# Start of the token-projection phase: constants set-up moved inside it, first loads issued from the scalar queue, spatial-weight transposes placed later on the tensor engine

A Trainium2 kernel in raw Bass, reviewed for correctness before it was run.

## The reference

~~~python
import jax, jax.numpy as jnp
from jax import lax
import numpy as np
D_MODEL = 1024
BATCH = 1
SEQ = 2048
DEPTH = 1
DEC_BATCH = 8
DEC_SEQ = 4
PAST_LEN = 2048
PAGE_SIZE = 128
PLE_DIM = 256
N_HEADS_SB = 8
HEAD_DIM_SB = 64
D_SB = N_HEADS_SB * HEAD_DIM_SB
N_GROUPS_MLP = 8
GROUP_DIM_MLP = 64
D_MLP = N_GROUPS_MLP * GROUP_DIM_MLP
D_MIX = D_SB + D_MLP
D_IN = 3 * D_SB + 2 * D_MLP
CHUNK = 128
Q_BLOCK = 128
D_FF = 2816
CONV_W = 3
EPS = 1e-6
SB_BIAS_INIT = -7.0
kernel_name = "hymba_stickbreak_chunkmlp_convffn_ple_step"
def rmsnorm(x, g):
    xf = x.astype(jnp.float32)
    xf = xf * lax.rsqrt(jnp.mean(xf * xf, axis=-1, keepdims=True) + EPS)
    return (xf * g.astype(jnp.float32)).astype(x.dtype)
def split_projection(hn, w_in):
    z = hn @ w_in
    q, k, v, u, vm = jnp.split(z, [D_SB, 2 * D_SB, 3 * D_SB, 3 * D_SB + D_MLP], axis=-1)
    heads = lambda t: t.reshape(t.shape[:-1] + (N_HEADS_SB, HEAD_DIM_SB))
    return heads(q), heads(k), heads(v), jax.nn.gelu(u), jax.nn.gelu(vm)
def stick_breaking(q, k, v, sb_bias, q_pos, k_pos):
    z = jnp.einsum('bqhd,bkhd->bhqk', q.astype(jnp.float32), k.astype(jnp.float32)) * (HEAD_DIM_SB ** -0.5)
    z = z + sb_bias.astype(jnp.float32)[None, :, None, None]
    mask = k_pos[None, :] < q_pos[:, None]
    log_1mb = jnp.where(mask, jax.nn.log_sigmoid(-z), 0.0)
    suffix = lax.cumsum(log_1mb, axis=3, reverse=True) - log_1mb
    a = jnp.where(mask, jnp.exp(jax.nn.log_sigmoid(z) + suffix), 0.0)
    o = jnp.einsum('bhqk,bkhd->bqhd', a, v.astype(jnp.float32))
    return o.astype(v.dtype)
def sb_prompt(q, k, v, sb_bias):
    b, s, h, d = q.shape
    nb = s // Q_BLOCK
    qb = jnp.moveaxis(q.reshape(b, nb, Q_BLOCK, h, d), 1, 0)
    k_pos = jnp.arange(s, dtype=jnp.int32)
    def block(args):
        q_blk, i = args
        q_pos = i * Q_BLOCK + jnp.arange(Q_BLOCK, dtype=jnp.int32)
        return stick_breaking(q_blk, k, v, sb_bias, q_pos, k_pos)
    ob = lax.map(block, (qb, jnp.arange(nb, dtype=jnp.int32)))
    return jnp.moveaxis(ob, 0, 1).reshape(b, s, h * d)
def causal_spatial_weights(w_s):
    return w_s * jnp.tril(jnp.ones((CHUNK, CHUNK), w_s.dtype))
def chunk_mlp_prompt(u, vm, w_s, b_s):
    b, s, _ = vm.shape
    vc = vm.reshape(b, s // CHUNK, CHUNK, N_GROUPS_MLP, GROUP_DIM_MLP)
    mixed = jnp.einsum('gts,bcsgd->bctgd', causal_spatial_weights(w_s), vc)
    mixed = mixed + jnp.swapaxes(b_s, 0, 1)[:, :, None]
    return u * mixed.reshape(b, s, D_MLP)
def chunk_mlp_sample(u, vm, w_s, b_s):
    b, t, _ = vm.shape
    vc = vm.reshape(b, t, N_GROUPS_MLP, GROUP_DIM_MLP)
    w = causal_spatial_weights(w_s)[:, :t, :t]
    mixed = jnp.einsum('gts,bsgd->btgd', w, vc) + jnp.swapaxes(b_s[:, :t], 0, 1)[:, :, None]
    return u * mixed.reshape(b, t, D_MLP)
def mix_merge(o_sb, o_mlp, gn_sb, gn_mlp, w_out):
    return jnp.concatenate([rmsnorm(o_sb, gn_sb), rmsnorm(o_mlp, gn_mlp)], axis=-1) @ w_out
def conv_ffn(hn, prefix, w_up, conv_w, conv_b, w_down):
    gate, up = jnp.split(hn @ w_up, 2, axis=-1)
    t = gate.shape[1]
    gp = jnp.concatenate([prefix.astype(gate.dtype), gate], axis=1)
    conv = conv_b
    for j in range(CONV_W):
        conv = conv + conv_w[j] * gp[:, j:j + t]
    y = (jax.nn.gelu(conv) * up) @ w_down
    return y, gp[:, gp.shape[1] - (CONV_W - 1):]
def per_layer_embedding(h, p_i, g, w_gate, w_proj):
    gate = jax.nn.sigmoid(rmsnorm(h, g) @ w_gate)
    return h + gate * (p_i @ w_proj)
def setup_inputs(seed: int = 0) -> dict:
    key = jax.random.key(seed)
    ks = jax.random.split(key, 28)
    f32 = jnp.float32
    nrm = lambda k, shape, scale: jax.random.normal(k, shape, f32) * scale
    n_pages = PAST_LEN // PAGE_SIZE
    n_used = DEC_BATCH * n_pages
    n_phys = n_used + n_used // 4
    page_table = jax.random.permutation(ks[0], n_phys)[:n_used].reshape(DEC_BATCH, n_pages).astype(jnp.int32)
    return {
        "x_prompt": nrm(ks[1], (BATCH, SEQ, D_MODEL), 1.0),
        "x_sample": nrm(ks[2], (DEC_BATCH, DEC_SEQ, D_MODEL), 1.0),
        "cache_k": nrm(ks[3], (DEPTH, n_phys, PAGE_SIZE, N_HEADS_SB, HEAD_DIM_SB), 1.0),
        "cache_v": nrm(ks[4], (DEPTH, n_phys, PAGE_SIZE, N_HEADS_SB, HEAD_DIM_SB), 1.0),
        "state_conv": nrm(ks[5], (DEPTH, DEC_BATCH, CONV_W - 1, D_FF), 1.0),
        "page_table": page_table,
        "p_prompt": nrm(ks[6], (DEPTH, BATCH, SEQ, PLE_DIM), 1.0),
        "p_sample": nrm(ks[7], (DEPTH, DEC_BATCH, DEC_SEQ, PLE_DIM), 1.0),
        "norm_mix_g": 1.0 + nrm(ks[8], (DEPTH, D_MODEL), 0.1),
        "w_in": nrm(ks[9], (DEPTH, D_MODEL, D_IN), D_MODEL ** -0.5),
        "sb_bias": SB_BIAS_INIT + nrm(ks[24], (DEPTH, N_HEADS_SB), 0.5),
        "gn_sb": 1.0 + nrm(ks[10], (DEPTH, D_SB), 0.1),
        "gn_mlp": 1.0 + nrm(ks[11], (DEPTH, D_MLP), 0.1),
        "w_spatial": nrm(ks[12], (DEPTH, N_GROUPS_MLP, CHUNK, CHUNK), CHUNK ** -0.5),
        "b_spatial": 1.0 + nrm(ks[13], (DEPTH, N_GROUPS_MLP, CHUNK), 0.1),
        "w_out": nrm(ks[14], (DEPTH, D_MIX, D_MODEL), D_MIX ** -0.5),
        "norm_ffn_g": 1.0 + nrm(ks[15], (DEPTH, D_MODEL), 0.1),
        "w_up": nrm(ks[16], (DEPTH, D_MODEL, 2 * D_FF), D_MODEL ** -0.5),
        "conv_w": nrm(ks[17], (DEPTH, CONV_W, D_FF), CONV_W ** -0.5),
        "conv_b": nrm(ks[18], (DEPTH, D_FF), 0.02),
        "w_down": nrm(ks[19], (DEPTH, D_FF, D_MODEL), D_FF ** -0.5),
        "norm_ple_g": 1.0 + nrm(ks[20], (DEPTH, D_MODEL), 0.1),
        "w_ple_gate": nrm(ks[21], (DEPTH, D_MODEL, D_MODEL), D_MODEL ** -0.5),
        "w_ple_proj": nrm(ks[22], (DEPTH, PLE_DIM, D_MODEL), PLE_DIM ** -0.5),
        "final_norm_g": 1.0 + nrm(ks[23], (D_MODEL,), 0.1),
    }
def reference(x_prompt, x_sample, cache_k, cache_v, state_conv, page_table, p_prompt, p_sample,
              norm_mix_g, w_in, sb_bias, gn_sb, gn_mlp, w_spatial, b_spatial, w_out,
              norm_ffn_g, w_up, conv_w, conv_b, w_down,
              norm_ple_g, w_ple_gate, w_ple_proj, final_norm_g):
    n_pages = page_table.shape[1]
    past = n_pages * PAGE_SIZE
    bp = x_prompt.shape[0]
    dec_b, dec_t = x_sample.shape[0], x_sample.shape[1]
    q_pos_s = past + jnp.arange(dec_t, dtype=jnp.int32)
    k_pos_s = jnp.arange(past + dec_t, dtype=jnp.int32)
    hp, hs = x_prompt, x_sample
    kp_l, vp_l, ks_l, vs_l, cp_l, cs_l, ms_l = [], [], [], [], [], [], []
    for i in range(DEPTH):
        q, k, v, u, vm = split_projection(rmsnorm(hp, norm_mix_g[i]), w_in[i])
        o_sb = sb_prompt(q, k, v, sb_bias[i])
        o_mlp = chunk_mlp_prompt(u, vm, w_spatial[i], b_spatial[i])
        hp = hp + mix_merge(o_sb, o_mlp, gn_sb[i], gn_mlp[i], w_out[i])
        zero_prefix = jnp.zeros((bp, CONV_W - 1, D_FF), hp.dtype)
        y, conv_p = conv_ffn(rmsnorm(hp, norm_ffn_g[i]), zero_prefix, w_up[i], conv_w[i], conv_b[i], w_down[i])
        hp = hp + y
        hp = per_layer_embedding(hp, p_prompt[i], norm_ple_g[i], w_ple_gate[i], w_ple_proj[i])
        kp_l.append(k); vp_l.append(v); cp_l.append(conv_p)
        q, k, v, u, vm = split_projection(rmsnorm(hs, norm_mix_g[i]), w_in[i])
        k_past = cache_k[i][page_table].reshape(dec_b, past, N_HEADS_SB, HEAD_DIM_SB)
        v_past = cache_v[i][page_table].reshape(dec_b, past, N_HEADS_SB, HEAD_DIM_SB)
        k_all = jnp.concatenate([k_past, k.astype(k_past.dtype)], axis=1)
        v_all = jnp.concatenate([v_past, v.astype(v_past.dtype)], axis=1)
        o_sb = stick_breaking(q, k_all, v_all, sb_bias[i], q_pos_s, k_pos_s).reshape(dec_b, dec_t, D_SB)
        o_mlp = chunk_mlp_sample(u, vm, w_spatial[i], b_spatial[i])
        hs = hs + mix_merge(o_sb.astype(hs.dtype), o_mlp, gn_sb[i], gn_mlp[i], w_out[i])
        y, conv_s = conv_ffn(rmsnorm(hs, norm_ffn_g[i]), state_conv[i], w_up[i], conv_w[i], conv_b[i], w_down[i])
        hs = hs + y
        hs = per_layer_embedding(hs, p_sample[i], norm_ple_g[i], w_ple_gate[i], w_ple_proj[i])
        ks_l.append(k); vs_l.append(v); cs_l.append(conv_s); ms_l.append(vm)
    y_prompt = rmsnorm(hp, final_norm_g)
    y_sample = rmsnorm(hs, final_norm_g)
    k_prompt = jnp.stack(kp_l)
    v_prompt = jnp.stack(vp_l)
    k_sample = jnp.stack(ks_l)
    v_sample = jnp.stack(vs_l)
    conv_prompt = jnp.stack(cp_l)
    conv_sample = jnp.stack(cs_l)
    mlp_v_sample = jnp.stack(ms_l)
    return (y_prompt, y_sample, k_prompt, v_prompt, k_sample, v_sample, conv_prompt, conv_sample, mlp_v_sample)
_drawn_inputs = setup_inputs
def setup_inputs(seed=0):
    import zlib
    import numpy as np
    out = dict(_drawn_inputs(seed))
    spreads = {}
    factors = {'conv_b': 7.062, 'norm_ple_g': 4.627}
    for name, (base, spread) in spreads.items():
        noise = np.random.default_rng([zlib.crc32(name.encode()), seed]).standard_normal(out[name].shape)
        drawn = base * np.exp(spread * noise) if base else spread * noise
        out[name] = __import__('jax').numpy.asarray(drawn.astype(out[name].dtype))
    for name, factor in factors.items():
        out[name] = (out[name] * factor).astype(out[name].dtype)
    return out
~~~

## The kernel before

This version passed the check below.

Parts that the change does not touch are left out, as marked.

~~~python
from contextlib import ExitStack
import concourse.bass as bass
from concourse import mybir
F32 = mybir.dt.float32
F32R = mybir.dt.float32r
I32 = mybir.dt.int32
ALU = mybir.AluOpType
ACT = mybir.ActivationFunctionType
AX = mybir.AxisListType
P = 128
BANK = 512
EPS = 1e-6
CHUNK_COLS = 512
class Alloc:
    def __init__(self, nc, ctx, phase):
        self.nc, self.ctx, self.phase, self.sems = nc, ctx, phase, []
    def sb(self, name, shape, dt=F32):
        return self.ctx.enter_context(self.nc.sbuf_tensor(f"{self.phase}_{name}", shape, dt))
    def bank(self, name, shape=(P, BANK)):
        return self.ctx.enter_context(self.nc.psum_tensor(f"{self.phase}_{name}", list(shape), F32))
    def sem(self, name):
        self.sems.append(self.nc.alloc_semaphore(name=f"{self.phase}_{name}"))
        return self.sems[-1]
    def free_sems(self):
        with self.nc.Block() as block:
            @block.gpsimd
            def _(pool):
                self.nc.clear_and_free_semaphores(self.sems)
def f32(ap):
    return ap.bitcast(F32)
def wait_apart(eng, sem, value):
    eng.wait_ge(sem, 1)
    eng.wait_ge(sem, value)
def split_product(nc, out, stat_hi, stat_lo, mov_hi, mov_lo, first, last):
    nc.tensor.matmul(out, stat_hi, mov_hi, start=first, stop=False)
    nc.tensor.matmul(out, stat_hi, mov_lo, start=False, stop=False)
    return nc.tensor.matmul(out, stat_lo, mov_hi, start=False, stop=last)
def constants(nc, keep, T):
    with ExitStack() as ctx:
        m = Alloc(nc, ctx, "const")
        rows = m.sb("rows", [P, P])
        ps = m.bank("ps")
        made, loaded, turned, copied = m.sem("made"), m.sem("loaded"), m.sem("turned"), m.sem("copied")
        with nc.Block() as block:
            @block.sync
            def _(sp):
                at = 0
                for name in ("norm_mix_g", "gn_sb", "gn_mlp", "norm_ffn_g", "norm_ple_g", "final_norm_g", "conv_w", "conv_b"):
                    v = T[name]
                    v = v if name == "final_norm_g" else v[0]
                    v = v.rearrange("j (k p) -> (j k) p", p=P) if name == "conv_w" else v.rearrange("(k p) -> k p", p=P)
                    n = v.shape[0]
                    sp.dma_start(rows[at:at + n, :], v).then_inc(loaded, 16)
                    at += n
                assert at == P
                sp.dma_start(keep["page_table"][0:1, :], T["page_table"].rearrange("b n -> (b n)").rearrange("(a n) -> a n", a=1)).then_inc(loaded, 16)
                sp.dma_start(keep["sb_bias"][:, :], T["sb_bias"][0:1, :].to_broadcast([P, 8])).then_inc(loaded, 16)
                sp.wait_ge(loaded, 16 * 10)
            @block.gpsimd
            def _(pool):
                nc.gpsimd.memset(keep["ident"][:, :], 1.0).then_inc(made, 1)
                pool.wait_ge(made, 1)
                nc.gpsimd.affine_select(out=keep["ident"][:, :], in_=keep["ident"][:, :], pattern=[[-1, P]],
                                        compare_op=ALU.is_equal, fill=0.0, base=0, channel_multiplier=1).then_inc(made, 1)
                nc.gpsimd.memset(keep["mean1024"][:, :], 1.0 / 1024)
                nc.gpsimd.memset(keep["mean512"][:, :], 1.0 / 512)
                nc.gpsimd.memset(keep["eps"][:, :], EPS)
            @block.tensor
            def _(pe):
                pe.wait_ge(loaded, 16 * 10)
                pe.wait_ge(made, 2)
                nc.tensor.transpose(ps[:, 0:P], rows[:, :], keep["ident"][:, :]).then_inc(turned, 1)
            @block.vector
            def _(dve):
                dve.wait_ge(turned, 1)
                nc.vector.tensor_copy(keep["cols"][:, :], ps[:, 0:P]).then_inc(copied, 1)
G_MIX, G_OUT, G_FFN, G_PLE, G_FIN, CONV_W0, CONV_B0 = 0, 8, 16, 24, 32, 40, 106
def project_mlp(nc, keep, T, D):
    NT = 17
    with ExitStack() as ctx:
        m = Alloc(nc, ctx, "pa")
        w_hi = m.sb("w_hi", [P, 8, 3 * BANK], F32R)
        w_lo = m.sb("w_lo", [P, 8, 3 * BANK], F32R)
        w_raw = [m.sb(f"w_raw{n}", [P, 4, BANK]) for n in range(2)]
        x_raw = [m.sb(f"x_raw{n}", [P, 1024]) for n in range(2)]
        p_raw = [m.sb(f"p_raw{n}", [P, 256]) for n in range(2)]
        xT = [m.sb(f"xT{n}", [P, 8, P]) for n in range(2)]
        x_hi = [m.sb(f"x_hi{n}", [P, 8, P], F32R) for n in range(2)]
# ... lines 89 to 94 left out
        oT = [m.sb(f"oT{n}", [P, 4, P]) for n in range(2)]
        ws = m.sb("ws", [P, 8, P])
        wsT = m.sb("wsT", [P, 8, P])
        wsT32 = m.sb("wsT32", [32, 8, 32])
        bs_raw = m.sb("bs_raw", [8, P])
        bs = m.sb("bs", [P, 8])
        bs32 = m.sb("bs32", [32, 8])
# ... lines 102 to 107 left out
        o_rs = [m.sb(f"o_rs{n}", [P, 1]) for n in range(2)]
        ps_acc = [m.bank(f"ps_acc{n}") for n in range(2)]
        ps_x = m.bank("ps_x", (P, 2 * BANK))
        ps_p = m.bank("ps_p")
        ps_o = m.bank("ps_o")
        ps_mix = m.bank("ps_mix")
        ps_junk = m.bank("ps_junk")
        w_loaded = [m.sem(f"w_loaded{n}") for n in range(2)]
        w_hi_done, w_lo_done = m.sem("w_hi_done"), m.sem("w_lo_done")
        s_loaded, s_masked, s_turned, s_copied, s_zeroed, s_small = (
            m.sem(n) for n in ("s_loaded", "s_masked", "s_turned", "s_copied", "s_zeroed", "s_small"))
        x_loaded = [m.sem(f"x_loaded{n}") for n in range(2)]
        p_loaded = [m.sem(f"p_loaded{n}") for n in range(2)]
        x_turned, p_turned, acc_ready, mixed_ready, o_turned = (
            m.sem(n) for n in ("x_turned", "p_turned", "acc_ready", "mixed_ready", "o_turned"))
        sq_done, rms_done, xT_ready, vm_ready, u_ready, v_ready, osq_done = (
            m.sem(n) for n in ("sq_done", "rms_done", "xT_ready", "vm_ready", "u_ready", "v_ready", "osq_done"))
        hi_ready, lo_ready, pT_ready, ms_done, rs_ready, gated, o_rs_done, o_ready, oT_ready = (
            m.sem(n) for n in ("hi_ready", "lo_ready", "pT_ready", "ms_done", "rs_ready", "gated", "o_rs_done", "o_ready", "oT_ready"))
        xT_stored = [m.sem(f"xT_stored{n}") for n in range(2)]
        pT_stored = [m.sem(f"pT_stored{n}") for n in range(2)]
        oT_stored = [m.sem(f"oT_stored{n}") for n in range(2)]
        v_stored = [m.sem(f"v_stored{n}") for n in range(2)]
        vm_stored = m.sem("vm_stored")
        x_src, p_src = T["x_prompt"][0], T["p_prompt"][0, 0]
        xs_src, ps_src = T["x_sample"].rearrange("b t d -> (b t) d"), T["p_sample"][0].rearrange("b t d -> (b t) d")
        XT, PT, MIXT = (D[n].rearrange("(k p) t -> p k t", p=P) for n in ("XT", "PT", "MIXT"))
        v_out = T["v_prompt"][0, 0].rearrange("t h d -> t (h d)")
        vs_out = T["v_sample"][0].rearrange("b t h d -> (b t) (h d)")
        w_in = T["w_in"][0].rearrange("(k p) n -> p k n", p=P)
        COLS = (2048, 1536, 1024)
        with nc.Block() as block:
            @block.sync
            def _(sp):
                def load(at, s):
                    rows = P if at is not None else 32
                    a = x_src[bass.ds(at, P), :] if at is not None else xs_src
                    b = p_src[bass.ds(at, P), :] if at is not None else ps_src
                    sp.dma_start(x_raw[s][0:rows, :], a).then_inc(x_loaded[s], 16)
                    sp.dma_start(p_raw[s][0:rows, :], b).then_inc(p_loaded[s], 16)
                def store_turned(count, at, s, rows=P):
                    at = bass.ds(at, rows)
                    wait_apart(sp, xT_ready, count)
                    sp.dma_start(XT[:, :, at], xT[s][:, :, 0:rows]).then_inc(xT_stored[s], 16)
                    sp.wait_ge(pT_ready, count)
                    sp.dma_start(PT[:, :, at], pT[s][:, :, 0:rows]).then_inc(pT_stored[s], 16)
                def store_o(count, at, s, rows=P):
                    sp.wait_ge(oT_ready, count)
                    sp.dma_start(MIXT[:, 4:8, bass.ds(at, rows)], oT[s][:, :, 0:rows]).then_inc(oT_stored[s], 16)
                load(0, 0)
                for c in range(3):
                    for half in range(2):
                        n = 2 * c + half
                        if n >= 2:
                            sp.wait_ge(w_lo_done, 4 * (n - 1))
                        sp.dma_start(w_raw[n % 2][:, :, :],
                                     w_in[:, 4 * half:4 * half + 4, COLS[c]:COLS[c] + BANK]).then_inc(w_loaded[n % 2], 16)
                    if c == 0:
                        sp.dma_start(ws[:, :, :], T["w_spatial"][0].rearrange("g t s -> t g s")).then_inc(s_loaded, 16)
                        sp.dma_start(bs_raw[:, :], T["b_spatial"][0]).then_inc(s_loaded, 16)
                        load(P, 1)
                store_turned(1, 0, 0)
                sp.wait_ge(s_copied, 3)
                sp.wait_ge(s_zeroed, 1)
                for b in range(8):
                    sp.dma_start(wsT32[4 * b:4 * b + 4, :, 4 * b:4 * b + 4], wsT[0:4, :, 0:4]).then_inc(s_small, 16)
                    sp.dma_start(bs32[4 * b:4 * b + 4, :], bs[0:4, :]).then_inc(s_small, 16)
                with sp.Fori(0, 7) as i:
                    for s in range(2):
                        t = 2 * i + s
                        at, at1, at2 = t * P, (t + 1) * P, (t + 2) * P
                        one, two, squares = sp.snap(t + 1), sp.snap(t + 2), sp.snap(2 * t + 2)
                        sp.wait_ge(x_turned, one)
                        sp.wait_ge(p_turned, one)
                        sp.wait_ge(sq_done, squares)
                        load(at2, s)
                        store_turned(two, at1, 1 - s)
                        store_o(one, at, s)
                sp.wait_ge(x_turned, 15)
                sp.wait_ge(p_turned, 15)
                sp.wait_ge(sq_done, 30)
                load(None, 0)
                store_turned(16, 15 * P, 1)
                store_o(15, 14 * P, 0)
                store_turned(17, 16 * P, 0, 32)
# ... lines 193 to 202 left out
            def _(pool):
                nc.gpsimd.memset(wsT32[:, :, :], 0.0).then_inc(s_zeroed, 1)
                pool.wait_ge(s_loaded, 32)
                nc.gpsimd.affine_select(out=ws[:, :, :], in_=ws[:, :, :], pattern=[[0, 8], [-1, P]], compare_op=ALU.is_ge,
                                        fill=0.0, base=0, channel_multiplier=1).then_inc(s_masked, 1)
            @block.tensor
            def _(pe):
                def turn_x(s, loads):
                    pe.wait_ge(x_loaded[s], 16 * loads)
                    for k in range(8):
                        last = nc.tensor.transpose(ps_x[:, k * P:(k + 1) * P], x_raw[s][:, k * P:(k + 1) * P], keep["ident"][:, :])
                    last.then_inc(x_turned, 1)
                    pe.wait_ge(p_loaded[s], 16 * loads)
                    for k in range(2):
                        last = nc.tensor.transpose(ps_p[:, k * P:(k + 1) * P], p_raw[s][:, k * P:(k + 1) * P], keep["ident"][:, :])
                    last.then_inc(p_turned, 1)
                def project(t, s, c, tile0=False):
                    for k in range(8):
                        if tile0 and k % 4 == 0:
                            pe.wait_ge(w_lo_done, 8 * c + k + 4)
                        last = split_product(nc, ps_acc[(3 * s + c) % 2][:, :], x_hi[s][:, k, :], x_lo[s][:, k, :],
                                             w_hi[:, k, c * BANK:(c + 1) * BANK], w_lo[:, k, c * BANK:(c + 1) * BANK],
                                             k == 0, k == 7)
                    last.then_inc(acc_ready, 1)
                def tile(t, s, next_loads, rows=P, first=False):
                    pe.wait_ge(lo_ready, t + 1)
                    pe.wait_ge(u_ready, t + 1)
                    project(t, s, 0, first)
                    if next_loads is not None:
                        pe.wait_ge(xT_ready, t + 1)
                        pe.wait_ge(pT_ready, t + 1)
                        turn_x(1 - s, next_loads)
                    if first:
                        pe.wait_ge(s_copied, 3)
                    pe.wait_ge(v_ready, t + 1)
                    project(t, s, 1, first)
                    pe.wait_ge(vm_ready, t + 1)
                    if not first:
                        pe.wait_ge(gated, 2 * t)
                    w = wsT if rows == P else wsT32
                    if rows != P:
                        pe.wait_ge(s_small, 16 * 16)
                    for g in range(8):
                        last = nc.tensor.matmul(ps_mix[0:rows, g * 64:g * 64 + 64], w[0:rows, g, 0:rows],
                                                vm[s][0:rows, g * 64:g * 64 + 64], start=True, stop=True)
                    last.then_inc(mixed_ready, 1)
                    project(t, s, 2, first)
                    pe.wait_ge(o_ready, t + 1)
                    if not first:
                        pe.wait_ge(oT_ready, t)
                    for k in range(4):
                        last = nc.tensor.transpose(ps_o[:, k * P:k * P + rows], o[s][0:rows, k * P:(k + 1) * P],
                                                   keep["ident"][0:rows, 0:rows])
                    last.then_inc(o_turned, 1)
                turn_x(0, 1)
                pe.wait_ge(s_masked, 1)
                for half in range(2):
                    for g in range(4):
                        last = nc.tensor.transpose((ps_mix, ps_o)[half][:, g * P:(g + 1) * P], ws[:, 4 * half + g, :], keep["ident"][:, :])
                    last.then_inc(s_turned, 1)
                nc.tensor.transpose(ps_acc[1][:, 0:8], bs_raw[:, :], keep["ident"][0:8, 0:8]).then_inc(s_turned, 1)
                tile(0, 0, 1, first=True)
                tile(1, 1, 2)
                with pe.Fori(1, 7) as i:
                    tile(2 * i, 0, i + 1)
                    tile(2 * i + 1, 1, i + 2)
                tile(14, 0, 8)
                tile(15, 1, 9)
                tile(16, 0, None, 32)
            @block.scalar
            def _(act):
                def prepare(t, s, loads, first=False):
                    act.wait_ge(x_loaded[s], 16 * loads)
                    for half in range(2):
                        if not first or half:
                            act.wait_ge(sq_done, 2 * t + half)
                        nc.scalar.activation(ps_junk[:, :], x_raw[s][:, half * BANK:(half + 1) * BANK], ACT.Square,
                                             accum_out=x_sq[s][:, half:half + 1]).then_inc(sq_done, 1)
                    act.wait_ge(x_turned, t + 1)
                    if not (isinstance(loads, int) and loads == 1):
                        act.wait_ge(xT_stored[s], 16 * (loads - 1))
                    nc.scalar.activation(xT[s][:, :, :].rearrange("p k t -> p (k t)"), ps_x[:, :], ACT.Copy).then_inc(xT_ready, 1)
                def root_x(t, s):
                    act.wait_ge(ms_done, t + 1)
                    nc.scalar.activation(x_rms[s][:, :], x_ms[s][:, :], ACT.Sqrt, bias=keep["eps"][:, :], scale=1.0 / 1024)\
                        .then_inc(rms_done, 1)
                def tile(t, s, next_loads, v_stores, rows=P):
# ... lines 290 to 292 left out
                    act.wait_ge(acc_ready, 3 * t + 1)
                    nc.scalar.activation(vm[s][:, :], ps_acc[(3 * s) % 2][:, :], ACT.Gelu_apprx_tanh, scale=scale).then_inc(vm_ready, 1)
                    if next_loads is not None:
                        prepare(t + 1, 1 - s, next_loads)
                    act.wait_ge(acc_ready, 3 * t + 2)
                    nc.scalar.activation(u[s][:, :], ps_acc[(3 * s + 1) % 2][:, :], ACT.Gelu_apprx_tanh, scale=scale).then_inc(u_ready, 1)
                    act.wait_ge(gated, 2 * t + 2)
                    nc.scalar.activation(ps_junk[0:rows, :], o[s][0:rows, :], ACT.Square, accum_out=o_sq[s][0:rows, :]).then_inc(osq_done, 1)
                    act.wait_ge(osq_done, t + 1)
                    nc.scalar.activation(o_rms[s][0:rows, :], o_sq[s][0:rows, :], ACT.Sqrt, bias=keep["eps"][0:rows, :],
                                         scale=1.0 / 512).then_inc(rms_done, 1)
                    if next_loads is not None:
                        root_x(t + 1, 1 - s)
                    act.wait_ge(acc_ready, 3 * t + 3)
                    if v_stores is not None:
                        act.wait_ge(v_stored[s], 16 * v_stores)
                    nc.scalar.activation(v[s][:, :], ps_acc[(3 * s + 2) % 2][:, :], ACT.Copy, scale=scale).then_inc(v_ready, 1)
                    act.wait_ge(v_ready, t + 2)
                    dst = v_out[bass.ds(at, P), :] if rows == P else vs_out
# ... lines 312 to 316 left out
                for c in range(3):
                    for k in range(8):
                        n = 2 * c + k // 4
                        if k % 4 == 0:
                            act.wait_ge(w_loaded[n % 2], 16 * (n // 2 + 1))
                        nc.scalar.activation(w_hi[:, k, c * BANK:(c + 1) * BANK], w_raw[n % 2][:, k % 4, :], ACT.Copy,
                                             scale=keep["cols"][:, G_MIX + k:G_MIX + k + 1]).then_inc(w_hi_done, 1)
                tile(0, 0, 1, None)
# ... lines 325 to 334 left out
            def _(dve):
# ... lines 336 to 347 left out
                def copy_p(t, s, stores):
                    dve.wait_ge(p_turned, t + 1)
                    if stores is not None:
                        dve.wait_ge(pT_stored[s], 16 * stores)
                    nc.vector.tensor_copy(pT[s][:, :, :].rearrange("p k t -> p (k t)"), ps_p[:, 0:2 * P]).then_inc(pT_ready, 1)
                def tile(t, s, nxt, stores, stores_next, rows=P):
# ... lines 354 to 359 left out
                    nc.vector.tensor_tensor(
                        o[s][0:rows, :].rearrange("p (g d) -> p g d", g=8), ps_mix[0:rows, :].rearrange("p (g d) -> p g d", g=8),
                        b[0:rows, :].unsqueeze(2).to_broadcast([rows, 8, 64]), ALU.add).then_inc(gated, 1)
                    dve.wait_ge(gated, 2 * t + 1)
# ... lines 364 to 375 left out
                    if rows == P:
                        nc.vector.tensor_copy(oT[s][:, :, :].rearrange("p k t -> p (k t)"), ps_o[:, :]).then_inc(oT_ready, 1)
                    else:
                        nc.vector.tensor_copy(oT[s][:, :, 0:rows], ps_o[:, :].rearrange("p (k t) -> p k t", k=4)[:, :, 0:rows])\
# ... lines 380 to 385 left out
                for c in range(3):
                    for k in range(8):
                        n = 2 * c + k // 4
                        dve.wait_ge(w_hi_done, 8 * c + k + 1)
                        nc.vector.scalar_tensor_tensor(
                            w_lo[:, k, c * BANK:(c + 1) * BANK], w_raw[n % 2][:, k % 4, :], keep["cols"][:, G_MIX + k:G_MIX + k + 1],
                            f32(w_hi[:, k, c * BANK:(c + 1) * BANK]), ALU.mult, ALU.subtract).then_inc(w_lo_done, 1)
                    if c == 0:
                        dve.wait_ge(s_turned, 3)
                        nc.vector.tensor_copy(wsT[:, 0:4, :].rearrange("p g t -> p (g t)"), ps_mix[:, :]).then_inc(s_copied, 1)
                        nc.vector.tensor_copy(wsT[:, 4:8, :].rearrange("p g t -> p (g t)"), ps_o[:, :]).then_inc(s_copied, 1)
                        nc.vector.tensor_copy(bs[:, :], ps_acc[1][:, 0:8]).then_inc(s_copied, 1)
                tile(0, 0, True, None, None)
                tile(1, 1, True, None, 1)
# ... lines 400 to 406 left out
def project_qk(nc, keep, T, D):
    with ExitStack() as ctx:
# ... lines 409 to 427 left out
        XT = D["XT"].rearrange("(k p) t -> p k t", p=P)
        KT, QT = (D[n].rearrange("(k p) t -> p k t", p=P) for n in ("KT", "QT"))
# ... lines 430 to 432 left out
        COLS = (BANK, 0)
        with nc.Block() as block:
            @block.sync
            def _(sp):
                def load(at, s):
                    sp.dma_start(xT[s][:, :, :], XT[:, :, bass.ds(at, P)]).then_inc(x_loaded[s], 16)
                def store(count, at, s, which):
                    ready, src, dst, stored = (kT_ready, kT, KT, kT_stored) if which == "k" else (qT_ready, qT, QT, qT_stored)
                    wait_apart(sp, ready, count)
                    sp.dma_start(dst[:, :, bass.ds(at, P)], src[s][:, :, :]).then_inc(stored[s], 16)
                sp.dma_start(xT[0][:, :, 0:32], XT[:, :, 2048:2080]).then_inc(x_loaded[0], 16)
                sp.dma_start(xT[0][:, :, 32:P], XT[:, :, 0:P - 32]).then_inc(x_loaded[0], 16)
                for n in range(4):
                    c, half = n // 2, n % 2
                    sp.dma_start(w_raw[n][:, :, :], w_in[:, 4 * half:4 * half + 4, COLS[c]:COLS[c] + BANK]).then_inc(w_loaded[n], 16)
                load(0, 1)
                sp.wait_ge(lo_ready, 1)
# ... lines 450 to 465 left out
            def _(pe):
                def project(out, s, c, first, ready):
                    for kt in range(8):
                        if first and kt % 4 == 0:
                            pe.wait_ge(w_lo_done, 8 * c + kt + 4)
                        last = split_product(nc, out[:, :], x_hi[s][:, kt, :], x_lo[s][:, kt, :],
                                             w_hi[:, kt, c * BANK:(c + 1) * BANK], w_lo[:, kt, c * BANK:(c + 1) * BANK],
# ... lines 473 to 503 left out
            def _(act):
# ... lines 505 to 515 left out
                for c in range(2):
                    for kt in range(8):
                        n = 2 * c + kt // 4
                        if kt % 4 == 0:
                            act.wait_ge(w_loaded[n], 16)
                        nc.scalar.activation(w_hi[:, kt, c * BANK:(c + 1) * BANK], w_raw[n][:, kt % 4, :], ACT.Copy,
                                             scale=keep["cols"][:, G_MIX + kt:G_MIX + kt + 1]).then_inc(w_hi_done, 1)
# ... lines 523 to 531 left out
            def _(dve):
                def prepare(n, s, loads, rs_at):
                    dve.wait_ge(x_loaded[s], 16 * loads)
                    nc.vector.tensor_copy(x_hi[s][:, :, :], xT[s][:, :, :]).then_inc(hi_ready, 1)
                    dve.wait_ge(hi_ready, n + 1)
# ... lines 537 to 554 left out
                for c in range(2):
                    for kt in range(8):
                        n = 2 * c + kt // 4
                        dve.wait_ge(w_hi_done, 8 * c + kt + 1)
                        nc.vector.scalar_tensor_tensor(
                            w_lo[:, kt, c * BANK:(c + 1) * BANK], w_raw[n][:, kt % 4, :], keep["cols"][:, G_MIX + kt:G_MIX + kt + 1],
                            f32(w_hi[:, kt, c * BANK:(c + 1) * BANK]), ALU.mult, ALU.subtract).then_inc(w_lo_done, 1)
                def step(j, odd, stored=True):
                    n = 2 * j + odd
# ... lines 564 to 580 left out
def attend_prompt(nc, keep, T, D):
    HEADS, NQ, LAG = 8, 16, 3
    PER = 2 * NQ
# ... lines 584 to 586 left out
    NG, NR, NE, NO = sum(granules), sum(groups), sum(evens), sum(odds)
    def before(counts, total, s):
        return sum(counts[:s]) if s >= 0 else sum(counts[:s + PER]) - total
    with ExitStack() as ctx:
# ... lines 591 to 616 left out
        v_src = T["v_prompt"][0, 0].rearrange("(kt p) h d -> p kt h d", p=P)
        def iterations(eng, tick, drain=True):
            for s in range(PER):
                tick(0, s)
# ... lines 621 to 631 left out
        HIGH_PARTS, LOW_PART = 5, 8
# ... lines 633 to 638 left out
        with nc.Block() as block:
            @block.sync
            def _(sp):
                def load(h):
                    rows = bass.ds(64 * h, 64)
                    for raw, src in ((k_raw, D["KT"]), (q_raw, D["QT"])):
                        for half in range(2):
                            sp.dma_start(raw[64 * half:64 * half + 64, :], src[rows, :]).then_inc(loaded, 16)
                def load_v(h, slot):
                    sp.dma_start(v[slot][:, :, :].unsqueeze(2), v_src[:, :, bass.ds(h, 1), :]).then_inc(v_loaded[slot], 16)
# ... lines 649 to 763 left out
            def _(act):
# ... lines 765 to 802 left out
                def quad_out(it, quad):
                    act.wait_ge(o_ready, 8 * it + quad + 1)
                    act.wait_ge(oT_stored[quad % 2], 64 * it + 16 * (quad // 2) + 16)
                    nc.scalar.activation(oT[quad % 2][:, :], ps_o[quad % 2][0:64, :], ACT.Copy).then_inc(oT_done, 1)
                    act.wait_ge(sum_done, 8 * it + quad + 1)
                    nc.scalar.activation(sq[:, :], ps_o[quad % 2][0:64, :], ACT.Square).then_inc(osq_done, 1)
                act.sem_inc(b_done, 2)
                act.sem_inc(oT_stored[0], 16)
# ... lines 811 to 820 left out
            def _(dve):
# ... lines 822 to 863 left out
                nc.vector.tensor_copy(far_r[:, :], far[:, :]).then_inc(cast, 1)
                nc.vector.tensor_copy(ident_r[:, :], keep["ident"][:, :]).then_inc(cast, 1)
                for part in range(3):
                    high_operand(0, 0, part)
# ... lines 868 to 872 left out
def attend_sample(nc, keep, T, D):
    GROUPS, PB, STEPS, RING = 2, 4, 16, 8
    KEYS = 2048
    with ExitStack() as ctx:
# ... lines 877 to 902 left out
        N_MASKS = 10
        caches = [T[n][0].rearrange("n p h d -> p n (h d)") for n in ("cache_k", "cache_v")]
        v_src = T["v_sample"][0].rearrange("b t h d -> t b (h d)")
        def load_pages(eng, g, part, odd):
            with eng.Fori(0, STEPS // RING) as turn:
                for slot in range(odd, RING, 2):
                    wait_apart(eng, page_used, eng.snap(2 * STEPS * g + STEPS * part + RING * turn + slot + 1))
                    for p in range(4):
                        at = 16 * PB * g + 4 * (RING // PB) * turn + 16 * (slot % PB) + 4 * (slot // PB) + p
# ... lines 912 to 914 left out
        with nc.Block() as block:
# ... lines 916 to 929 left out
            def _(pe):
# ... lines 931 to 942 left out
                with pe.Fori(0, GROUPS) as g:
# ... lines 944 to 971 left out
                    pe.wait_ge(aT_even, 3 * g + 2)
                    nc.tensor.transpose(ps_t[0][0:4, 0:P], beta[:, KEYS:KEYS + 4], keep["ident"][:, :]).then_inc(a_turned, 1)
                    for k in range(STEPS):
                        j, bi = k // PB, k % PB
# ... lines 976 to 1036 left out
            def _(dve):
                ident = keep["ident"]
                nc.vector.tensor_reduce(row_head[:, :], ident[:, :].rearrange("p (b h q) -> p h b q", b=PB, h=8), AX.XY, ALU.add).then_inc(masks, 1)
                nc.vector.tensor_reduce(row_query[:, :], ident[:, :].rearrange("p (b h q) -> p q b h", b=PB, h=8), AX.XY, ALU.add).then_inc(masks, 1)
                nc.vector.tensor_reduce(merge[:, :].rearrange("p (b q) -> p b q", b=PB), ident[:, :].rearrange("p (b h q) -> p b q h", b=PB, h=8),
                                        AX.X, ALU.add).then_inc(masks, 1)
# ... lines 1043 to 1088 left out
def finish_tokens(nc, keep, T, D):
    NB, TB, NJ = 5, 416, 22
    SLABS, UNITS = 88, 76
    O_AT, U_AT, D_AT, P_AT = 0, 8, 52, 76
    OU, UU, DU, PU = 0, 8, 52, 60
    MIX_ORDER = (4, 5, 6, 7, 0, 1, 2, 3)
    MIX_AT = 2
    with ExitStack() as ctx:
# ... lines 1097 to 1135 left out
        XT, PT, MIXT = (D[n].rearrange("(k p) t -> p k t", p=P) for n in ("XT", "PT", "MIXT"))
        def col(n, count=1):
            return keep["cols"][:, bass.ds(n, count)]
        STEPS, STEPS_LAST = 5, 11
        with nc.Block() as block:
# ... lines 1141 to 1188 left out
            def _(pe):
# ... lines 1190 to 1215 left out
                def turn_out(b):
                    for tt in range(4):
                        w = P if tt < 3 else 32
                        for half in range(2):
                            n = 2 * tt + half
                            pe.wait_ge(y_ready, 8 * b + 4 * half + 4)
                            pe.wait_ge(y_copied, 8 * b + n + 1)
                            for k in range(4):
# ... lines 1224 to 1288 left out
            def _(act):
# ... lines 1290 to 1309 left out
                def load_mix(at):
                    act.dma_start(mix[:, :, :], MIXT[:, :, bass.ds(at, TB)]).then_inc(mix_loaded, 16)
                    act.dma_start(rs_sb[:, :], D["RSB"][:, bass.ds(at, TB)]).then_inc(rs_loaded, 16)
                def load_x(b, at):
                    wait_apart(act, mix_lo, 8 * b + 8)
                    act.dma_start(mix[:, :, :], XT[:, :, bass.ds(at, TB)]).then_inc(h_loaded, 16)
                    act.dma_start(p_raw[:, :, :], PT[:, :, bass.ds(at, TB)]).then_inc(p_loaded, 16)
                def way_out(b, at, last):
                    for tt in range(4):
                        w = P if tt < 3 else 32
                        for half in range(2):
                            n = 2 * tt + half
                            act.wait_ge(y_turned, 8 * b + n + 2)
                            act.wait_ge(y_stored[n % 4], 32 * b + 16 * (n // 4) + 16)
                            nc.scalar.activation(y[n % 4][0:w, :], ps_t[half][0:w, :], ACT.Copy).then_inc(y_copied, 1)
                            act.wait_ge(y_copied, 8 * b + n + 3)
                            cols = slice(half * BANK, (half + 1) * BANK)
# ... lines 1327 to 1385 left out
            def _(dve):
# ... lines 1387 to 1453 left out
                def other_steps(b, last):
# ... lines 1455 to 1512 left out
                    for mt in range(8):
# ... lines 1514 to 1517 left out
                        if mt == 7:
                            dve.wait_ge(p_loaded, 16 * b + 16)
                            nc.vector.tensor_copy(f_hi[:, 0:2, :], p_raw[:, :, :]).then_inc(p_hi, 1)
                            dve.wait_ge(p_hi, b + 1)
                            nc.vector.tensor_tensor(f_lo[:, 0:2, :], p_raw[:, :, :], f32(f_hi[:, 0:2, :]), ALU.subtract).then_inc(p_lo, 1)
                    for q in range(4):
                        for e in range(2):
# ... lines 1525 to 1547 left out
                for k in range(2):
                    split(0, k, True)
                for i in range(8):
                    mix_parts(0, i)
                out_steps(0, False)
                with dve.Fori(0, NB - 1) as b:
                    other_steps(b, False)
                    out_steps(b + 1, True)
                other_steps(NB - 1, True)
                inverse(NB - 1, 2)
                for mt in range(8):
                    normalise(NB - 1, mt)
def program(nc, T):
    D = {n: nc.dram_tensor(n, s, F32, kind="Internal").ap() for n, s in
         (("XT", (1024, 2080)), ("PT", (256, 2080)), ("MIXT", (1024, 2080)), ("QT", (512, 2048)), ("KT", (512, 2048)),
          ("RSB", (P, 2080)))}
    with ExitStack() as ctx:
        m = Alloc(nc, ctx, "keep")
        keep = {
            "ident": m.sb("ident", [P, P]), "mean1024": m.sb("mean1024", [P, P]), "mean512": m.sb("mean512", [P, P]),
            "eps": m.sb("eps", [P, 1]), "cols": m.sb("cols", [P, P]), "rs": m.sb("rs", [P, 17]),
            "page_table": m.sb("page_table", [1, P], I32), "sb_bias": m.sb("sb_bias", [P, 8]),
            "qT_s": m.sb("qT_s", [P, 4, 32]), "kT_s": m.sb("kT_s", [P, 4, 32]),
        }
        constants(nc, keep, T)
        project_mlp(nc, keep, T, D)
        project_qk(nc, keep, T, D)
        attend_prompt(nc, keep, T, D)
        attend_sample(nc, keep, T, D)
        finish_tokens(nc, keep, T, D)
_OUTS = (
    ("y_prompt", (1, 2048, 1024)), ("y_sample", (8, 4, 1024)),
    ("k_prompt", (1, 1, 2048, 8, 64)), ("v_prompt", (1, 1, 2048, 8, 64)),
    ("k_sample", (1, 8, 4, 8, 64)), ("v_sample", (1, 8, 4, 8, 64)),
    ("conv_prompt", (1, 1, 2, 2816)), ("conv_sample", (1, 8, 2, 2816)), ("mlp_v_sample", (1, 8, 4, 512)),
)
def kernel(**inputs):
    import numpy as np
    import concourse.bacc as bacc
    from concourse.bass_utils import run_bass_kernel_spmd
    nc = bacc.Bacc("TRN2", target_bir_lowering=False, num_devices=1)
    arrays, T = {}, {}
    for name, value in inputs.items():
        a = np.ascontiguousarray(value)
        arrays[f"in_{name}_dram"] = a
        T[name] = nc.dram_tensor(f"in_{name}_dram", a.shape, mybir.dt.from_np(a.dtype), kind="ExternalInput").ap()
    for name, shape in _OUTS:
        T[name] = nc.dram_tensor(f"out_{name}_dram", shape, F32, kind="ExternalOutput").ap()
    program(nc, T)
# ... lines 1597 to 1599 left out
~~~

## The change

The change shortens the kernel's start. `constants` now runs after `project_mlp` has allocated its buffers, so the first activation tile, the first two weight halves and the first embedding tile load from the scalar queue while the constants are still being built. The constants transpose borrows `ps_junk`, because the phase already owns all eight PSUM banks. On the tensor engine the spatial-weight transposes move behind the first projection and the second tile's transposes, so the first matmuls no longer wait for the masked spatial weights.

~~~diff
--- before.py
+++ after.py
@@ -34,13 +34,12 @@
 def split_product(nc, out, stat_hi, stat_lo, mov_hi, mov_lo, first, last):
     nc.tensor.matmul(out, stat_hi, mov_hi, start=first, stop=False)
     nc.tensor.matmul(out, stat_hi, mov_lo, start=False, stop=False)
     return nc.tensor.matmul(out, stat_lo, mov_hi, start=False, stop=last)
-def constants(nc, keep, T):
+def constants(nc, keep, T, ps, first_loads):
     with ExitStack() as ctx:
         m = Alloc(nc, ctx, "const")
         rows = m.sb("rows", [P, P])
-        ps = m.bank("ps")
         made, loaded, turned, copied = m.sem("made"), m.sem("loaded"), m.sem("turned"), m.sem("copied")
         with nc.Block() as block:
             @block.sync
             def _(sp):
@@ -55,8 +54,11 @@
                 assert at == P
                 sp.dma_start(keep["page_table"][0:1, :], T["page_table"].rearrange("b n -> (b n)").rearrange("(a n) -> a n", a=1)).then_inc(loaded, 16)
                 sp.dma_start(keep["sb_bias"][:, :], T["sb_bias"][0:1, :].to_broadcast([P, 8])).then_inc(loaded, 16)
                 sp.wait_ge(loaded, 16 * 10)
+            @block.scalar
+            def _(act):
+                first_loads(act)
             @block.gpsimd
             def _(pool):
                 nc.gpsimd.memset(keep["ident"][:, :], 1.0).then_inc(made, 1)
                 pool.wait_ge(made, 1)
@@ -135,17 +137,31 @@
         v_out = T["v_prompt"][0, 0].rearrange("t h d -> t (h d)")
         vs_out = T["v_sample"][0].rearrange("b t h d -> (b t) (h d)")
         w_in = T["w_in"][0].rearrange("(k p) n -> p k n", p=P)
         COLS = (2048, 1536, 1024)
+        def load_x(eng, at, s):
+            rows = P if at is not None else 32
+            a = x_src[bass.ds(at, P), :] if at is not None else xs_src
+            eng.dma_start(x_raw[s][0:rows, :], a).then_inc(x_loaded[s], 16)
+        def load_p(eng, at, s):
+            rows = P if at is not None else 32
+            b = p_src[bass.ds(at, P), :] if at is not None else ps_src
+            eng.dma_start(p_raw[s][0:rows, :], b).then_inc(p_loaded[s], 16)
+        def load_half(eng, n):
+            c, half = divmod(n, 2)
+            eng.dma_start(w_raw[n % 2][:, :, :], w_in[:, 4 * half:4 * half + 4, COLS[c]:COLS[c] + BANK]).then_inc(w_loaded[n % 2], 16)
+        def first_loads(act):
+            load_x(act, 0, 0)
+            load_half(act, 0)
+            load_half(act, 1)
+            load_p(act, 0, 0)
+        constants(nc, keep, T, ps_junk, first_loads)
         with nc.Block() as block:
             @block.sync
             def _(sp):
                 def load(at, s):
-                    rows = P if at is not None else 32
-                    a = x_src[bass.ds(at, P), :] if at is not None else xs_src
-                    b = p_src[bass.ds(at, P), :] if at is not None else ps_src
-                    sp.dma_start(x_raw[s][0:rows, :], a).then_inc(x_loaded[s], 16)
-                    sp.dma_start(p_raw[s][0:rows, :], b).then_inc(p_loaded[s], 16)
+                    load_x(sp, at, s)
+                    load_p(sp, at, s)
                 def store_turned(count, at, s, rows=P):
                     at = bass.ds(at, rows)
                     wait_apart(sp, xT_ready, count)
                     sp.dma_start(XT[:, :, at], xT[s][:, :, 0:rows]).then_inc(xT_stored[s], 16)
@@ -153,20 +169,14 @@
                     sp.dma_start(PT[:, :, at], pT[s][:, :, 0:rows]).then_inc(pT_stored[s], 16)
                 def store_o(count, at, s, rows=P):
                     sp.wait_ge(oT_ready, count)
                     sp.dma_start(MIXT[:, 4:8, bass.ds(at, rows)], oT[s][:, :, 0:rows]).then_inc(oT_stored[s], 16)
-                load(0, 0)
-                for c in range(3):
-                    for half in range(2):
-                        n = 2 * c + half
-                        if n >= 2:
-                            sp.wait_ge(w_lo_done, 4 * (n - 1))
-                        sp.dma_start(w_raw[n % 2][:, :, :],
-                                     w_in[:, 4 * half:4 * half + 4, COLS[c]:COLS[c] + BANK]).then_inc(w_loaded[n % 2], 16)
-                    if c == 0:
-                        sp.dma_start(ws[:, :, :], T["w_spatial"][0].rearrange("g t s -> t g s")).then_inc(s_loaded, 16)
-                        sp.dma_start(bs_raw[:, :], T["b_spatial"][0]).then_inc(s_loaded, 16)
-                        load(P, 1)
+                sp.dma_start(ws[:, :, :], T["w_spatial"][0].rearrange("g t s -> t g s")).then_inc(s_loaded, 16)
+                sp.dma_start(bs_raw[:, :], T["b_spatial"][0]).then_inc(s_loaded, 16)
+                load(P, 1)
+                for n in range(2, 6):
+                    sp.wait_ge(w_lo_done, 4 * (n - 1))
+                    load_half(sp, n)
                 store_turned(1, 0, 0)
                 sp.wait_ge(s_copied, 3)
                 sp.wait_ge(s_zeroed, 1)
                 for b in range(8):
@@ -232,8 +242,9 @@
                         pe.wait_ge(xT_ready, t + 1)
                         pe.wait_ge(pT_ready, t + 1)
                         turn_x(1 - s, next_loads)
                     if first:
+                        turn_spatial()
                         pe.wait_ge(s_copied, 3)
                     pe.wait_ge(v_ready, t + 1)
                     project(t, s, 1, first)
                     pe.wait_ge(vm_ready, t + 1)
@@ -253,15 +264,16 @@
                     for k in range(4):
                         last = nc.tensor.transpose(ps_o[:, k * P:k * P + rows], o[s][0:rows, k * P:(k + 1) * P],
                                                    keep["ident"][0:rows, 0:rows])
                     last.then_inc(o_turned, 1)
+                def turn_spatial():
+                    pe.wait_ge(s_masked, 1)
+                    for half in range(2):
+                        for g in range(4):
+                            last = nc.tensor.transpose((ps_mix, ps_o)[half][:, g * P:(g + 1) * P], ws[:, 4 * half + g, :], keep["ident"][:, :])
+                        last.then_inc(s_turned, 1)
+                    nc.tensor.transpose(ps_acc[1][:, 0:8], bs_raw[:, :], keep["ident"][0:8, 0:8]).then_inc(s_turned, 1)
                 turn_x(0, 1)
-                pe.wait_ge(s_masked, 1)
-                for half in range(2):
-                    for g in range(4):
-                        last = nc.tensor.transpose((ps_mix, ps_o)[half][:, g * P:(g + 1) * P], ws[:, 4 * half + g, :], keep["ident"][:, :])
-                    last.then_inc(s_turned, 1)
-                nc.tensor.transpose(ps_acc[1][:, 0:8], bs_raw[:, :], keep["ident"][0:8, 0:8]).then_inc(s_turned, 1)
                 tile(0, 0, 1, first=True)
                 tile(1, 1, 2)
                 with pe.Fori(1, 7) as i:
                     tile(2 * i, 0, i + 1)
@@ -1568,9 +1580,8 @@
             "eps": m.sb("eps", [P, 1]), "cols": m.sb("cols", [P, P]), "rs": m.sb("rs", [P, 17]),
             "page_table": m.sb("page_table", [1, P], I32), "sb_bias": m.sb("sb_bias", [P, 8]),
             "qT_s": m.sb("qT_s", [P, 4, 32]), "kT_s": m.sb("kT_s", [P, 4, 32]),
         }
-        constants(nc, keep, T)
         project_mlp(nc, keep, T, D)
         project_qk(nc, keep, T, D)
         attend_prompt(nc, keep, T, D)
         attend_sample(nc, keep, T, D)
~~~

## The check

The check is the build for the chip, then a run in the instruction-level simulator with its race detector on. The run must end, and the outputs must be finite and agree with the reference within bounds. The ways it can end:

A. it passes
B. a data race: two accesses to the same memory (SBUF, PSUM or DRAM) that nothing orders, a PSUM bank conflict among them
C. a semaphore race: a wait that different increments can meet, or an increment or clear that is not ordered with a wait and can change what the wait sees
D. deadlock or hang: instructions wait on each other for ever, whether the build finds the cycle, the simulator stops, or the run times out
E. NaN or inf turns up in an output or on the way
F. wrong values: finite, but they differ from the reference by more than the check allows
G. a read of memory that was never written or still holds another tile's data, or an access out of bounds
H. the build refuses the kernel: no space, an operand or instruction that the hardware rules do not allow, or a check of the builder such as low-precision accumulation
I. the chip stops the program with an error

## The review, before the run

**Deadlock around `s_turned` (highest risk).** DVE finishes the eight `w_lo` pieces of c=0 and then blocks on `dve.wait_ge(s_turned, 3)`. `turn_spatial` now runs inside PE's `tile(0, ...)`, so everything PE waits for before it must come from work ahead of that DVE wait.
- `lo_ready >= 1` and `pT_ready >= 1` come from DVE's preparation of tile 0. The code from `for c in range(3)` through `tile(1, 1, True, None, 1)` is shown and does not contain it. The tile arguments `stores` and `stores_next` show that a tile prepares its successor. Tile 0's preparation must therefore sit in the omitted lines before the loop, ahead of the wait.
- `u_ready >= 1` needs a seed increment. PE and the pool show none, so it belongs to the omitted ACT prologue. The old PE stream needed the same seed.
- `project(0, 0, 0, True)` waits for `w_lo_done` 4 and 8. Both are reached within c=0.
- `xT_ready >= 1` comes from ACT's prologue, which needs only `turn_x(0, 1)`, PE's first work.
- `x_loaded[1]`, `p_loaded[1]` and `s_loaded` 32 are issued by SP before its first `w_lo_done` wait. `s_masked` follows on the pool.

ACT may stall in c=2, since `load_half(sp, 4)` waits for `w_lo_done` 12, which DVE reaches only after `s_turned`. PE needs nothing from ACT after c=0 until past `turn_spatial`. No cycle remains.

**PSUM banks.**
- Bank budget: `ps_acc` 2, `ps_x` 2, then `ps_p`, `ps_o`, `ps_mix` and `ps_junk` make 8. Dropping the private `ps` is required, and its replacement is large enough.
- `ps_junk`: PE writes it and DVE reads it in the constants block; ACT's `Square` first writes it in the next block. The block boundary orders them. The passing version already relied on that boundary for `cols` (written by DVE, read by ACT with no wait on `copied`) and for `eps`.
- `ps_acc[1][:, 0:8]`: at t=0 the c=0 projection uses bank 0 and c=1 uses bank 1. The bias transpose lies between them, and `pe.wait_ge(s_copied, 3)` precedes c=1.
- `ps_mix` and `ps_o`: their next writers, the mixing matmuls and the `o` transposes, also follow the `s_copied` wait.
- `ps_x` and `ps_p`: the second `turn_x` still waits for `xT_ready` and `pT_ready`.

**Semaphores now fed from two queues.**
- `w_loaded[0]` gets 16 from ACT, then 16 from SP after `w_lo_done` 4. That count implies ACT has already passed its wait for 16. Slot 1 is the same with `w_lo_done` 8.
- `x_loaded[0]` and `p_loaded[0]` get their second 16 only after SP waits for `x_turned`, `p_turned` and `sq_done`, so each earlier wait has been met.
- No two of these DMAs are in flight on one semaphore. The DMA page of the Trainium skill warns that shared in-flight increments can satisfy a wait early; that cannot happen here.
- `s_loaded` has two DMAs and is waited at the full 32.
- Constants' `loaded` keeps ten DMAs and a wait for 160.

**In-flight loads across the boundary.** The four ACT loads write `x_raw[0]`, `w_raw[0]`, `w_raw[1]` and `p_raw[0]`, which are allocated for the whole phase. Every consumer waits on the load's own semaphore, or, like DVE's read of `w_raw`, on `w_hi_done`, which ACT raises after that wait. `rows` is a separate allocation, freed after its transpose.

**Reuse of `w_raw`.** `for n in range(2, 6)` with `4 * (n - 1)` gives 4, 8, 12, 16, as before. Each half is overwritten only after DVE has read it, and ACT read it earlier still.

**Space and build.** `project_mlp` holds about 178 KiB per partition and `keep` about 5 KiB; `rows` adds 512 bytes. The SBUF page of the Trainium skill gives about 208 KiB usable. `turn_spatial` is defined after `tile` but before its first call. `COLS` precedes `load_half`. ACT already issues DMAs elsewhere.

**Numerics and reads.** Apart from the bank of the constants transpose, operands, slices and arithmetic are unchanged; otherwise only issue order and queue differ. `bs_raw` and `ws` are complete before their transposes.

**Least trusted place.** The DVE wait on `s_turned` against PE's new position for `turn_spatial`, because part of the proof rests on omitted prologue lines.

Chances: A 88%, B 4%, C 2%, D 3%, E 0.5%, F 0.5%, G 0.5%, H 1%, I 0.5%.

Forecast: A.

## The result

The version passed the check.

## An earlier try

An earlier version of this change was refused by the build:

~~~text
AssertionError: ran out of PSUM while allocating tensor const_ps (dt.float32[128, 512])
  line 1585, in program: project_mlp(nc, keep, T, D)
  line 158, in project_mlp: constants(nc, keep, T, first_loads)
  line 42, in constants: ps = m.bank("ps")
  line 20, in bank: return self.ctx.enter_context(self.nc.psum_tensor(f"{self.phase}_{name}", list(shape), F32))
~~~

From that version to this one:

~~~diff
--- before.py
+++ after.py
@@ -29,23 +29,22 @@
 def f32(ap):
     return ap.bitcast(F32)
 def wait_apart(eng, sem, value):
     eng.wait_ge(sem, 1)
     eng.wait_ge(sem, value)
 def split_product(nc, out, stat_hi, stat_lo, mov_hi, mov_lo, first, last):
     nc.tensor.matmul(out, stat_hi, mov_hi, start=first, stop=False)
     nc.tensor.matmul(out, stat_hi, mov_lo, start=False, stop=False)
     return nc.tensor.matmul(out, stat_lo, mov_hi, start=False, stop=last)
-def constants(nc, keep, T, first_loads):
+def constants(nc, keep, T, ps, first_loads):
     with ExitStack() as ctx:
         m = Alloc(nc, ctx, "const")
         rows = m.sb("rows", [P, P])
-        ps = m.bank("ps")
         made, loaded, turned, copied = m.sem("made"), m.sem("loaded"), m.sem("turned"), m.sem("copied")
         with nc.Block() as block:
             @block.sync
             def _(sp):
                 at = 0
                 for name in ("norm_mix_g", "gn_sb", "gn_mlp", "norm_ffn_g", "norm_ple_g", "final_norm_g", "conv_w", "conv_b"):
                     v = T[name]
                     v = v if name == "final_norm_g" else v[0]
                     v = v.rearrange("j (k p) -> (j k) p", p=P) if name == "conv_w" else v.rearrange("(k p) -> k p", p=P)
@@ -149,19 +148,19 @@
             eng.dma_start(p_raw[s][0:rows, :], b).then_inc(p_loaded[s], 16)
         def load_half(eng, n):
             c, half = divmod(n, 2)
             eng.dma_start(w_raw[n % 2][:, :, :], w_in[:, 4 * half:4 * half + 4, COLS[c]:COLS[c] + BANK]).then_inc(w_loaded[n % 2], 16)
         def first_loads(act):
             load_x(act, 0, 0)
             load_half(act, 0)
             load_half(act, 1)
             load_p(act, 0, 0)
-        constants(nc, keep, T, first_loads)
+        constants(nc, keep, T, ps_junk, first_loads)
         with nc.Block() as block:
             @block.sync
             def _(sp):
                 def load(at, s):
                     load_x(sp, at, s)
                     load_p(sp, at, s)
                 def store_turned(count, at, s, rows=P):
                     at = bass.ds(at, rows)
                     wait_apart(sp, xT_ready, count)
~~~

## Which parts matter

Each of these was run through the same check:

- the change without its part at lines 143 to 168 (from `rows = P if at is not None else 32`) of the kernel before: failed with a data race ("RaceCondition: Single-core race (core 0) / WRITE(pa_x_raw0) without proper synchronization with prior op WRITE(pa_x_raw0) that updates pa_x_loaded0 to 16, but this WRITE only waited on pa_x_loaded0 >= 0. Both are SDMA packets (numbered per (queue, engine) ring, over the whole run, in the order their producers registered them): prior is packets on HWDGE queue of Activation (qActDynamicHW) engines 0,1,2,3,4,5,6,7,8,9,10,11,12,13,14,15 (#0 on engine 0); current is packets on HWDGE queue of SP (qSPDynamicHW) engines 0,1,2,3,4,5,6,7,8,9,10,11,12,13,14,15 (#10")

## Why

**PSUM space.** The phase holds `ps_acc` (2 banks), `ps_x` (2), `ps_p`, `ps_o`, `ps_mix` and `ps_junk`, which makes eight, the whole memory. The earlier try also kept `ps = m.bank("ps")` inside `constants` and was refused with "ran out of PSUM while allocating tensor const_ps". Passing `ps_junk` removes the ninth bank. PE and DVE use it in the constants block; ACT's `Square` first writes it in the next block.

**Early loads.** ACT now issues the first loads of `x_raw[0]`, `w_raw[0]`, `w_raw[1]` and `p_raw[0]` from the constants block, with no wait in that block. SP must therefore not issue them again. The run without the part at lines 143 to 168 kept SP's `load(0, 0)` and failed: the SP write "only waited on pa_x_loaded0 >= 0" while the prior write, on the Activation queue, updates that semaphore to 16. So the block boundary did not order that pair of DMAs.

In the passing version, later writes are ordered through the data's consumers:
- SP's `load_half(sp, 2)` follows `sp.wait_ge(w_lo_done, 4)`. DVE's fourth piece follows `w_hi_done` 4, and ACT reached that only after `w_loaded[0]` was 16. Half 3 follows in the same way from `w_lo_done` 8.
- SP's next write to `x_raw[0]` and `p_raw[0]` comes at i=0, s=0 of the Fori. It follows waits for `x_turned` 1, `p_turned` 1 and `sq_done` 2.

**Place of `turn_spatial`.** In code order, DVE finishes the eight `w_lo` pieces of c=0 and then stops at `dve.wait_ge(s_turned, 3)`, so `w_lo_done` stays at 8. PE reaches `turn_spatial` after `project(0, 0, 0, True)` and the second `turn_x`. The projection needs `w_lo_done` 4 and 8, and the transposes need `x_loaded[1]` and `p_loaded[1]`. SP issues those loads, and `ws` and `bs_raw`, before its first `w_lo_done` wait. These needs therefore come from ahead of the DVE wait; PE's other waits there (`lo_ready`, `u_ready`, `xT_ready`, `pT_ready`) rest on the left-out prologues.

Two slips would have closed a cycle (both not run):
- `load(P, 1)` placed after `for n in range(2, 6)`. SP would stop at n=4 on `w_lo_done` 12. DVE would stand at `s_turned` with the count at 8. PE would stand at `x_loaded[1]`, ahead of `turn_spatial`.
- `turn_spatial()` placed after `project(t, s, 1, first)`. PE would stop at `pe.wait_ge(s_copied, 3)`, or at `w_lo_done` 12 if that wait moved too, while DVE waits for PE's `s_turned`.

**Banks after the move.** At t=0 the c=0 projection fills `ps_acc[0]`, so the bias transpose into `ps_acc[1]` lands in a bank with no live sum. `pe.wait_ge(s_copied, 3)` then holds PE until DVE has copied `ps_mix`, `ps_o` and `ps_acc[1]`. Those copies come before the c=1 projection, the mixing matmuls and the `o` transposes. Without that wait the c=1 projection would still wait for `w_lo_done` 12, which DVE raises with instructions that stand behind the copies; whether the check would accept that alone was not run.

**Not settled.** The ACT and DVE prologues are left out above. That they supply `lo_ready`, `pT_ready`, `xT_ready` and the seed of `u_ready` before the cycle could close is inferred from the waits and from the pass. No run isolates the move of `turn_spatial` or what orders `ps_junk` across the blocks. No timing is shown.

## On a chip

A simulator pass does not show that the earlier loads save time on a chip. The Trainium skill's page "DMA: Bandwidth & Descriptors" says that DMAs from SP and ACT share the same 16 DMA engines and interleave, so, apart from the sequencer's time to issue them, any gain from these loads must come from starting before the constants finish, which nothing shown measures.

## The review in hindsight

The review was right. The deciding step was to list everything PE waits for ahead of `turn_spatial` and to set each against DVE's stop at `s_turned`. It included the point that the second tile's loads "are issued by SP before its first `w_lo_done` wait". Its bank count of eight, with the remark that dropping the private `ps` "is required", agrees with the build error of the earlier try.

There are three small flaws. The review took it as given that SP no longer issues the first loads and never said what that removal guards against; the run without that part failed with exactly this race. The figure "about 178 KiB per partition" is given without a sum. The declarations printed above come to roughly 151 KiB, so the rest is an estimate of left-out lines. The figure for `keep`, "about 5 KiB", is too high: its printed declarations come to about 3.6 KiB. None of these changed the forecast.

## What to carry to other kernels

When a load moves to another queue in an earlier block, remove the old issue. Then check that the next write of the buffer waits, directly or through other waits, for every consumer of the first load, because the left-out run shows a block boundary not ordering such DMAs. When set-up code moves inside a phase, count its PSUM banks together with the phase's own. When work moves later in one engine's stream, list what that engine waits for ahead of it and check that none of it lies behind the engine waiting for the moved work.
